# A change to a kernel

A Trainium2 kernel in raw Bass. Each change is traced through the code before it is run; then its result is given, and at the end why.

## The inputs

From the reference program:

~~~python
D_MODEL = 2048
BATCH = 1
SEQ = 512
DEPTH = 1
DEC_BATCH = 8
DEC_SEQ = 8
PAST_LEN = 4096
PAGE_SIZE = 128
HEAD_DIM = 128
N_Q_HEADS = 8
N_KV_HEADS = 2
ATTN_W = N_Q_HEADS * HEAD_DIM
KV_W = N_KV_HEADS * HEAD_DIM
LRU_W = D_MODEL // 2
N_LRU_BLOCKS = 8
LRU_BLOCK = LRU_W // N_LRU_BLOCKS
CONV_W = 4
LRU_C = 8.0
MIX_W = ATTN_W + LRU_W
IN_W = ATTN_W + 2 * KV_W + 2 * LRU_W
D_FF = 4 * D_MODEL
WINDOW = 128
ATTN_BLOCK = WINDOW
N_BUCKETS = 32
MAX_DISTANCE = 128
N_META = 16
EPS = 1e-6
kernel_name = "hymba_griffin_swa_sink_hybrid_step"
_drawn_inputs = setup_inputs
def setup_inputs(seed: int = 0) -> dict:
    key = jax.random.key(seed)
    ks = jax.random.split(key, 32)
    f32 = jnp.float32
    def nrm(k, shape, scale):
        return jax.random.normal(k, shape, f32) * scale
    kv_buf = min(WINDOW, PAST_LEN)
    u = jax.random.uniform(ks[15], (DEPTH, LRU_W), f32, 0.9, 0.999)
    a0 = u ** (1.0 / LRU_C)
    lru_lambda = jnp.log(a0) - jnp.log1p(-a0)
    return {
        "x_prompt": nrm(ks[0], (BATCH, SEQ, D_MODEL), 1.0),
        "x_sample": nrm(ks[1], (DEC_BATCH, DEC_SEQ, D_MODEL), 1.0),
        "cache_k_win": nrm(ks[2], (DEPTH, DEC_BATCH, kv_buf, N_KV_HEADS, HEAD_DIM), 1.0),
        "cache_v_win": nrm(ks[3], (DEPTH, DEC_BATCH, kv_buf, N_KV_HEADS, HEAD_DIM), 1.0),
        "state_conv": nrm(ks[4], (DEPTH, DEC_BATCH, CONV_W - 1, LRU_W), 1.0),
        "state_lru": nrm(ks[5], (DEPTH, DEC_BATCH, LRU_W), 0.5),
        "meta_tokens": nrm(ks[6], (N_META, D_MODEL), 1.0),
        "norm_mix_g": 1.0 + nrm(ks[7], (DEPTH, D_MODEL), 0.02),
        "w_in": nrm(ks[8], (DEPTH, D_MODEL, IN_W), D_MODEL ** -0.5),
        "conv_w": nrm(ks[9], (DEPTH, CONV_W, LRU_W), CONV_W ** -0.5),
        "conv_b": nrm(ks[10], (DEPTH, LRU_W), 0.01),
        "w_gate_a": nrm(ks[11], (DEPTH, N_LRU_BLOCKS, LRU_BLOCK, LRU_BLOCK), LRU_BLOCK ** -0.5),
        "b_gate_a": nrm(ks[12], (DEPTH, LRU_W), 0.01),
        "w_gate_x": nrm(ks[13], (DEPTH, N_LRU_BLOCKS, LRU_BLOCK, LRU_BLOCK), LRU_BLOCK ** -0.5),
        "b_gate_x": nrm(ks[14], (DEPTH, LRU_W), 0.01),
        "lru_lambda": lru_lambda,
        "attn_sinks": nrm(ks[16], (DEPTH, N_Q_HEADS), 1.0),
        "rel_bias": nrm(ks[17], (N_BUCKETS, N_Q_HEADS), 0.5),
        "attn_out_g": 1.0 + nrm(ks[18], (DEPTH, ATTN_W), 0.02),
        "rec_out_g": 1.0 + nrm(ks[19], (DEPTH, LRU_W), 0.02),
        "w_out": nrm(ks[20], (DEPTH, MIX_W, D_MODEL), MIX_W ** -0.5),
        "norm_mlp_g": 1.0 + nrm(ks[21], (DEPTH, D_MODEL), 0.02),
        "w_up": nrm(ks[22], (DEPTH, D_MODEL, D_FF), D_MODEL ** -0.5),
        "w_down": nrm(ks[23], (DEPTH, D_FF, D_MODEL), D_FF ** -0.5),
        "final_norm_g": 1.0 + nrm(ks[24], (D_MODEL,), 0.02),
    }
def setup_inputs(seed=0):
    import zlib
    import numpy as np
    out = dict(_drawn_inputs(seed))
    spreads = {}
    factors = {'b_gate_a': 24.069,
     'b_gate_x': 8.0,
     'attn_sinks': 8.0,
     'attn_out_g': 72.186,
     'rec_out_g': 68.452,
     'norm_mlp_g': 13.315,
     'final_norm_g': 22.616}
    for name, (base, spread) in spreads.items():
        noise = np.random.default_rng([zlib.crc32(name.encode()), seed]).standard_normal(out[name].shape)
        drawn = base * np.exp(spread * noise) if base else spread * noise
        out[name] = __import__('jax').numpy.asarray(drawn.astype(out[name].dtype))
    for name, factor in factors.items():
        out[name] = (out[name] * factor).astype(out[name].dtype)
    return out
~~~

## The kernel

This version passes the check below. Parts that the changes do not touch are left out, as marked.

~~~python
from contextlib import ExitStack
import numpy as np
import concourse.bass as bass
from concourse import mybir
F32 = mybir.dt.float32
F32R = mybir.dt.float32r
ALU = mybir.AluOpType
ACT = mybir.ActivationFunctionType
AX = mybir.AxisListType
P = 128
D_MODEL = 2048
SEQ = 512
# ... lines 13 to 25 left out
EPS = 1e-6
TP = META + SEQ
TS = DEC_B * DEC_T
# ... lines 29 to 31 left out
HA = TA // 2
KT = D_MODEL // P
BANK = 512
# ... lines 35 to 51 left out
NORM_HALF = [(0, HA), (HA, HA)]
# ... lines 53 to 70 left out
UP = D_FF // (2 * P)
DEPTH = KT // 2
DOWN = UP + DEPTH - 1
TILES2 = UP + DOWN
QSLOTS = DEPTH + 1
HW = HA
CW = 4 * HW
def window(v):
    if v < UP:
        return list(range(DEPTH))
    t = v - UP
    return list(range(max(0, t - DEPTH + 1), min(t + 1, UP)))
# ... lines 83 to 86 left out
def quad_at(v, j):
    return UP_SLOT[j] if v < UP else (DEPTH - 1 + j) % QSLOTS
def quad_number(v, j):
    return j if v < UP else DEPTH + j
# ... lines 91 to 97 stand in the diff
W_AT = [0]
for _v in range(TILES2):
# ... lines 100 to 106 stand in the diff
X3_SLOT = 4
def before(v):
    return max(w for w in range(v) if w not in PLAIN)
# ... lines 110 to 113 left out
HOMES = 11
HOME = []
for _v in range(TILES2):
    _t = _v - UP
    if 1 <= _t <= 3:
        HOME.append(1 + _t)
    elif _t > UP:
        HOME.append(5 + _t - UP - 1)
    else:
        HOME.append(_v % 2)
def stores_before(v):
    return sum(HOME[w] == HOME[v] for w in range(min(v, 2 * UP - 1)) if not UP <= w < FIRST_SEEDED)
def added_before(v):
    return sum(HOME[w] == HOME[v] for w in range(UP, min(v, FIRST_SEEDED)))
def loads_upto(v):
    return sum(HOME[w] == HOME[v] for w in range(FIRST_SEEDED, v + 1))
def norm_blocks(cols):
    c0, width = cols
    n = width // P
    return [c0 + t * P for t in range(n)] + [c0 + width - P], width - n * P
# ... lines 134 to 139 left out
        self.eng, self.sem, self.base, self.k = eng, sem, 0, 0
# ... lines 141 to 148 left out
def hymba_layer(nc, weights, x_t, params, consts, rel_bias, onehot, gy_mask, w_gates, cache_kt, cache_v,
# ... lines 150 to 152 left out
    hid_dram = nc.dram_tensor("hid_dram", [UP, P, CW], F32, kind="Internal").ap()
    hid_s = nc.dram_tensor("hid_s", [len(SUMMED), P, CW], F32, kind="Internal").ap()
    h_dram = nc.dram_tensor("h_dram", [DEPTH, P, CW], F32, kind="Internal").ap()
# ... lines 156 to 158 left out
    def region(size):
        at = top[0]
        top[0] = at + (size + 31) // 32 * 32
        return at
    def sb(name, shape, dt, offset):
        return nc.alloc_sbuf_tensor_at(name, [P] + shape, dt, offset=offset)
    def small(name, shape, dt=F32):
        return sb(name, shape, dt, region(4 * int(np.prod(shape))))
    QUAD = 2 * 7 * HW * 4
    CB = CW * 4
    quads_at = region(QSLOTS * QUAD)
# ... lines 170 to 190 left out
    nrm_b = small("nrm_b", [4, 6])
    lut = small("lut", [1])
    assert top[0] <= nc.sbuf_usable_end, top[0] - nc.sbuf_usable_end
    quad = sb("quad", [QSLOTS, 2, 7, HW], F32R, quads_at)
# ... lines 195 to 197 left out
    diff_b = sb("diff_b", [4, HW], F32, quads_at + 5 * QUAD)
# ... lines 199 to 202 left out
    x3_raw = sb("x3_raw", [3, HW], F32, quads_at + X3_SLOT * QUAD + QUAD // 2)
    w_pair = sb("w_pair", [3, 2, SLAB_K, P], F32R, pairs_at)
    ramp = sb("ramp", [3, 4, HW], F32, quads_at + 6 * QUAD)
    fin = sb("fin", [3, 4, HW], F32, quads_at + 3 * QUAD)
    fin_b = sb("fin_b", [3, 4, HW], F32, quads_at + 4 * QUAD)
    fin_sq = sb("fin_sq", [4, HW], F32, stage_at + 2 * CB)
# ... lines 209 to 215 stand in the diff
        if b < 2:
            return stage[:, b, :, :]
        if b < 5:
            return ramp[:, b - 2, :, :]
        return fin[:, b - 5, :, :] if b < 8 else fin_b[:, b - 8, :, :]
# ... lines 221 to 237 left out
    ident, ones = con[:, 0, :], con[:, 1, :]
# ... lines 239 to 251 left out
    at = reg_x
# ... lines 253 to 275 left out
    ps = ctx.enter_context(nc.psum_tensor("ps", [P, 8, BANK], F32))
    def sem(name):
        return ctx.enter_context(nc.semaphore(name))
# ... lines 279 to 297 left out
    sums_ready = sem("sums_ready")
    root_ready = sem("root_ready")
    var_ready = sem("var_ready")
    diag_ready = sem("diag_ready")
    spread_ready = sem("spread_ready")
# ... lines 303 to 349 left out
    wl_ready = sem("wl_ready")
    w_summed = sem("w_summed")
    prod_done = sem("prod_done")
    evac = sem("evac")
    s1_ready = sem("s1_ready")
    p4_ready = sem("p4_ready")
# ... lines 356 to 362 left out
    home_stored = [sem(f"home_stored{i}") for i in range(2)]
    home_added = [sem(f"home_added{i}") for i in range(2 + 3)]
    base_landed = [sem(f"base_landed{i}") for i in range(HOMES)]
# ... lines 366 to 373 left out
    s_landed = [sem(f"s_landed{i}") for i in range(2)]
    diff_hi = sem("diff_hi")
# ... lines 376 to 382 stand in the diff
    y_pool_ready = sem("y_pool_ready")
    stored = sem("stored")
# ... lines 385 to 387 left out
    def col(name, i=0, n=1):
        a = COL[name][0]
        return par[:, a + i:a + i + n]
# ... lines 391 to 398 left out
    def sample(buf, at):
        return buf[:, at:at + DEC_B * SEQ_S].rearrange("p (b t) -> p b t", b=DEC_B)
# ... lines 401 to 410 left out
    def w_block(v, b):
        return blk[:, (4 * v + b) % 6, 0:len(window(v)) * P]
# ... lines 413 to 448 left out
    def blk_wait(eng, v, b):
        eng.wait_ge(blk_landed[(4 * v + b) % 6], 16 * ((4 * v + b) // 6 + 1))
    block = ctx.enter_context(nc.Block())
    @block.sync
    def _(sp):
# ... lines 454 to 481 left out
        def w_load(v, b):
            if v >= TILES2:
                return
# ... lines 485 to 491 stand in the diff
            elif g == 5:
                sp.wait_ge(slab_used, SLABS)
            n = P * P * len(window(v))
            at = W_AT[v] + b * n
            sp.dma_start(w_block(v, b), w_mlp[at:at + n].rearrange("(p n) -> p n", p=P)).then_inc(blk_landed[g % 6], 16)
        def home_flat(v):
            return home(v).rearrange("p b n -> p (b n)")
        def store_hid(v):
            sp.wait_ge(hid_squared, v + 1)
            sp.dma_start(hid_dram[v], home_flat(v)).then_inc(home_stored[HOME[v]], 16)
        def store_sum(v):
            sp.wait_ge(evac, EV[v + 1])
            sp.dma_start(h_dram[(v - UP) % DEPTH], home_flat(v)).then_inc(home_stored[HOME[v]], 16)
        def base_load(v):
# ... lines 506 to 508 left out
            else:
                w = v - DEPTH
                if w < FIRST_SEEDED:
                    sp.wait_ge(home_added[HOME[w]], 16 * (added_before(w) + 1))
                else:
                    sp.wait_ge(home_stored[HOME[w]], 16 * (stores_before(w) + 1))
# ... lines 515 to 517 left out
        def upper_load(j):
# ... lines 519 to 521 left out
            sp.dma_start(quad_src(n)[:, 0:3, :].rearrange("p b n -> p (b n)"), hid_dram[j, :, 0:3 * HW]).then_inc(hid_landed, 16)
# ... lines 523 to 526 left out
        def hid_load(j):
# ... lines 528 to 533 left out
            sp.wait_ge(home_stored[HOME[j]], 16 * (stores_before(j) + 1))
            if j not in SUMMED:
                sp.dma_start(quad_src(n).rearrange("p b n -> p (b n)"), hid_dram[j]).then_inc(hid_landed, 16)
                return
            sp.dma_start(quad_src(n)[:, 0:3, :].rearrange("p b n -> p (b n)"), hid_dram[j, :, 0:3 * HW]).then_inc(hid_landed, 16)
# ... lines 539 to 541 left out
            sp.wait_ge(s_stored, 16 * (k + 1))
            sp.dma_start(diff_buf(n).rearrange("p b n -> p (b n)"), hid_s[k]).then_inc(s_landed[j % 2], 16)
        for b in range(4):
# ... lines 545 to 551 stand in the diff
                for b in (0, 1):
                    w_load(v + 2, b)
                sp.wait_ge(prod_done, PD[UP])
                sums_load(2)
                continue
            if v == 2 * UP - 1:
                sp.wait_ge(prod_done, PD[v])
                for t in (1, 2, 3):
                    base_load(2 * UP + t)
            if v == 2 * UP:
# ... lines 562 to 567 stand in the diff
                w_load(v + 1, 2)
                if v >= 1:
                    store_hid(v - 1)
            if FIRST_SEEDED - 1 <= v < 2 * UP and HOME[v + 1] < 2:
                base_load(v + 1)
            if v > UP:
                w_load(v + 1, 2)
            if v == UP - 1:
                sp.wait_ge(prod_done, PD[UP - 1] + 3)
                sp.dma_start(x3_raw[:, :, :], hid_dram[0:3, :, 3 * HW:CW].rearrange("j p n -> p j n")).then_inc(x3_landed, 16)
            w_load(v + 1, 3)
# ... lines 579 to 586 left out
            w_load(v + 2, 0)
            w_load(v + 2, 1)
            if v == UP + 1:
                hid_load(3)
            if v == UP + 1:
                store_hid(UP - 1)
            if v - 1 in SUMMED:
# ... lines 594 to 608 stand in the diff
            if b < 2:
                sp.wait_ge(home_stored[b], 16 * sum(HOME[w] == b for w in range(2 * UP - 1) if not UP <= w < FIRST_SEEDED))
            sp.wait_ge(home_added[b], 16 * sum(HOME[w] == b for w in range(UP, FIRST_SEEDED)))
        sp.wait_ge(stored, 16 * (2 + 16 + 3))
    @block.tensor
    def _(pe):
        def products(slot, k, buf, kk, first, last, meta=False):
# ... lines 616 to 618 left out
            for part, (w, lo) in enumerate(((wh, 0), (wh, 1), (wl, 0))):
                for half in range(2):
                    ins = nc.tensor.matmul(ps[:, banks[half], 0:width], w,
                                           act_tile(lo, kk)[:, c0 + half * width:c0 + (half + 1) * width],
# ... lines 623 to 650 left out
        def spread_half(src, bank):
            nc.tensor.matmul(ps[:, bank, 0:HW], ones, src, start=True, stop=True).then_inc(spread_ready, 1)
# ... lines 653 to 825 left out
        token_sums(acc, bank=4)
# ... lines 827 to 848 left out
        def bank_free(v, i):
# ... lines 850 to 862 left out
            else:
                at = {1: 1, 3: 2, 4: 4, 5: 5, 6: EVACS[v - 1]}[i]
# ... lines 865 to 915 left out
        def plain_unit(v):
            quads = window(v)
            for i, (k, f) in enumerate(((0, 0), (0, 1), (1, 1), (1, 0))):
# ... lines 919 to 936 left out
                ins.then_inc(prod_done, 1)
        def unit(v):
# ... lines 939 to 941 left out
            if v in PLAIN:
                plain_unit(v)
                return
            quads = window(v)
            newest = quad_number(v, quads[-1])
            for i in range(7):
                bank_free(v, i)
                pe.wait_ge(wl_ready, PD[v] + i + 1)
# ... lines 950 to 953 left out
                product(v, i, quads, True, True)
                if v == 1 and i == 0:
                    pe.wait_ge(diag_ready, 4)
                    spread_half(acc[:, 0:HW], 7)
# ... lines 958 to 986 stand in the diff
            act.wait_ge(raw_landed[slot % RAW], s * 8 + (16 - 8 * (slot % RAW)))
            if free:
                act.wait_ge(slab_used, s - (RING - 1))
            nc.scalar.activation(w_hi[slot][:, :, :], w_raw[:, slot % RAW, :].rearrange("p (k n) -> p k n", k=SLAB_K),
                                 ACT.Copy).then_inc(hi_ready, 1)
        def root(n, blocks=5, at=nrm):
            act.wait_ge(var_ready, n + 1)
            nc.scalar.activation(at[:, 0, 0:blocks], at[:, 1, 0:blocks], ACT.Sqrt).then_inc(root_ready, 1)
# ... lines 995 to 997 left out
        def x_high(k):
            nc.scalar.activation(act_tile(0, k)[:, :], x_raw[:, k, :], ACT.Copy, scale=col("g_mix", k))\
                .then_inc(xhi_ready, 1)
        def square_x(k):
            if k >= 3:
                act.wait_ge(x_added, k - 2)
            nc.scalar.activation(acc[:, :] if k == 0 else sq[:, k % 2, :], x_raw[:, k, :], ACT.Square).then_inc(x_squared, 1)
# ... lines 1005 to 1023 left out
        def tap0(n):
            act.wait_ge(group_out, n * 2 + 1)
            act.wait_ge(hist_ready, n + 1)
            nc.scalar.activation(xc[:, :], xp[:, 0:LT], ACT.Identity, bias=dcol("conv_b", n),
                                 scale=dcol("conv_w", n)).then_inc(tap0_ready, 1)
# ... lines 1029 to 1045 left out
        def gates(n):
# ... lines 1047 to 1056 left out
            nc.scalar.activation(t_a[:, :], t_a[:, :], ACT.Tanh, bias=sp2[:, bass.ds(n, 1)],
                                 scale=sp2[:, bass.ds(n, 1)]).then_inc(tau_ready, 1)
# ... lines 1059 to 1203 left out
        def store_h(j):
            act.wait_ge(e21_ready, j + 1)
            at = h_dram[j] if isinstance(j, int) else h_dram[bass.ds(j, 1)].rearrange("o p c -> (o p) c")
# ... lines 1207 to 1209 left out
        def gain_h(n):
# ... lines 1211 to 1213 left out
            nc.scalar.activation(quad_src(n)[:, 0:4:3, :], halves(h_tile(2 * n)), ACT.Copy,
                                 scale=col("g_mlp", 2 * n)).then_inc(u_ready, 1)
            nc.scalar.activation(quad_src(n)[:, 1:3, :], halves(h_tile(2 * n + 1)), ACT.Copy,
                                 scale=col("g_mlp", 2 * n + 1)).then_inc(u_ready, 1)
# ... lines 1218 to 1229 left out
        def quad_high(n):
# ... lines 1231 to 1248 left out
            else:
# ... lines 1250 to 1252 left out
                elif n <= DEPTH + 2:
                    act.wait_ge(prod_done, PD[UP - 1] + 3)
                else:
                    act.wait_ge(prod_done, PD[UP if n <= 2 * DEPTH else UP + n - DEPTH - 1])
            if EARLY <= n < DEPTH:
                nc.scalar.activation(quad[:, quad_slot(n), 0, 0, :], h_tile(2 * n)[:, 0:HW], ACT.Copy,
                                     scale=col("g_mlp", 2 * n))
                nc.scalar.activation(quad[:, quad_slot(n), 0, 1:3, :], halves(h_tile(2 * n + 1)), ACT.Copy,
                                     scale=col("g_mlp", 2 * n + 1)).then_inc(quad_hi, 1)
                return
            nc.scalar.activation(quad[:, quad_slot(n), 0, 0:3, :], quad_src(n)[:, 0:3, :], ACT.Copy).then_inc(quad_hi, 1)
        def diff_high(n):
# ... lines 1265 to 1268 left out
            if n == EARLY:
                act.wait_ge(rec_head, 2)
            if n in (DEPTH + 1, DEPTH + 2):
# ... lines 1272 to 1278 stand in the diff
                act.wait_ge(prod_done, o - 2)
            else:
                act.wait_ge(slab_used, SLABS - 3 + [0, 1, 3][i])
            if v in PLAIN:
                blk_wait(act, v, i)
            elif i in (0, 1, 6):
                blk_wait(act, v, {0: 0, 1: 3, 6: 2}[i])
# ... lines 1286 to 1291 stand in the diff
                act.wait_ge(base_landed[HOME[v]], 16 * loads_upto(v))
            if i == 2:
                act.wait_ge(p4_ready, STRASSEN[v])
            else:
                act.wait_ge(evac, EV[v - 1] + {1: 1, 5: 5, 6: EVACS[v - 1]}[i])
            nc.scalar.activation(ps[:, i, 0:HW], home(v)[:, {1: 0, 2: 3, 5: 2, 6: 1}[i], :], ACT.Copy,
                                 scale=1.0 if i in (1, 2) else -1.0).then_inc(seeded, 1)
        def square_hid(u):
            act.wait_ge(relu_ready, u + 1)
            nc.scalar.activation(home(u), home(u), ACT.Square).then_inc(hid_squared, 1)
        def first_product(v):
            act.wait_ge(prod_done, PD[v] + 1)
            if v >= 1:
                act.wait_ge(evac, EV[before(v)] + 2)
            nc.scalar.activation(part[:, 0, :], ps[:, 0, 0:HW], ACT.Copy).then_inc(s1_ready, 1)
        def fourth_product(v):
            act.wait_ge(prod_done, PD[v] + 3)
            if v >= 1:
                act.wait_ge(evac, EV[before(v)] + 4)
            nc.scalar.activation(part[:, 1, :], ps[:, 2, 0:HW], ACT.Copy).then_inc(p4_ready, 1)
        def x3_high():
            act.wait_ge(x3_landed, 16)
            nc.scalar.activation(quad[:, X3_SLOT, 0, 0:3, :], x3_raw[:, :, :], ACT.Copy).then_inc(x3_hi, 1)
        def plain_copy(v):
            act.wait_ge(prod_done, PD[v] + 4)
            home_free(act, v)
            nc.scalar.activation(home(v)[:, 0, :], ps[:, plain_bank(v), 0:HW], ACT.Copy).then_inc(plain_copied, 1)
# ... lines 1319 to 1333 left out
        def unit(v):
            if v in PLAIN:
# ... lines 1336 to 1342 stand in the diff
            if 2 <= v <= UP:
# ... lines 1344 to 1351 stand in the diff
            if v == 1:
                square_hid(0)
            if n is not None:
# ... lines 1355 to 1362 stand in the diff
                seed(v + 1, 2)
            w_round(v + 1, 1)
            if v == UP - 1:
                x3_high()
            if more:
# ... lines 1368 to 1372 left out
            if 2 * UP <= v < 2 * UP + 4:
                gain_fin(v - 2 * UP)
# ... lines 1375 to 1428 left out
        root(3)
        store_h(7)
        w_round(1, 2)
        def fin_square(f):
            v = 2 * UP - 1 + f
            act.wait_ge(evac, EV[v + 1])
            if f == 0:
                act.wait_ge(diff_lo, DEPTH + UP)
                nc.scalar.activation(fin_acc[:, :, :], home(v), ACT.Square).then_inc(fin_squared, 1)
            else:
                if f > 1:
                    act.wait_ge(fin_added, f - 1)
                nc.scalar.activation(fin_sq[:, :, :], home(v), ACT.Square).then_inc(fin_squared, 1)
        def gain_fin(f):
            v = 2 * UP - 1 + f
            act.wait_ge(fin_squared, f + 1)
            p = (f - 1) % DEPTH
            nc.scalar.activation(home(v)[:, 0:4:3, :], home(v)[:, 0:4:3, :], ACT.Copy, scale=col("g_fin", 2 * p))\
# ... lines 1447 to 1465 stand in the diff
        def w_low(s, slot, free=True):
            pool.wait_ge(raw_landed[slot % RAW], s * 8 + (16 - 8 * (slot % RAW)))
# ... lines 1468 to 1470 left out
            nc.gpsimd.tensor_tensor(w_lo[slot][:, :, :], w_raw[:, slot % RAW, :].rearrange("p (k n) -> p k n", k=SLAB_K),
                                    w_hi[slot][:, :, :].bitcast(F32), ALU.subtract).then_inc(lo_ready, 1)
# ... lines 1473 to 1554 left out
        def add_h(m, slot):
# ... lines 1556 to 1559 left out
            else:
                pool.wait_ge(h_added, m)
                nc.gpsimd.tensor_tensor(acc[:, META:T], acc[:, META:T], sq[:, slot, META:T], ALU.add).then_inc(h_added, 1)
# ... lines 1563 to 1575 left out
        for u in range(UP, FIRST_SEEDED):
            pool.wait_ge(evac, EV[u + 1])
            if u in PLAIN:
                pool.wait_ge(plain_copied, u - UP + 1)
            if UP < u < UP + 4:
# ... lines 1581 to 1588 stand in the diff
                nc.gpsimd.tensor_tensor(y, y, r, ALU.mult).then_inc(y_pool_ready, 1)
    @block.vector
    def _(dve):
        step = Steps(dve, dve_step)
        v = nc.vector
        def diagonals(n, features, cols=NORM_ALL, bank=7, at=nrm, dst=diag, meanwhile=None):
            starts, rest = norm_blocks(cols)
            nb = len(starts)
            full = (nb - 1) * P
            root, var, r, a = (at[:, i, 0:nb] for i in range(4))
            dve.wait_ge(sums_ready, n + 1)
            v.tensor_scalar(var, ps[:, bank, BANK - 8:BANK - 8 + nb], 1.0 / features, EPS, ALU.mult, ALU.add)\
                .then_inc(var_ready, 1)
            if meanwhile is not None:
                meanwhile()
            dve.wait_ge(var_ready, n + 1)
            dve.wait_ge(root_ready, n + 1)
            step(v.reciprocal(r, root))
# ... lines 1607 to 1664 left out
        diagonals(0, D_MODEL, NORM_X, meanwhile=lambda: slab_low(4))
# ... lines 1666 to 1742 left out
        step.base, step.k = first_base + NB * STEPS_REC, 0
# ... lines 1744 to 1839 left out
        def quad_diff(n):
# ... lines 1841 to 1850 left out
            v.tensor_tensor(d[:, 0:2, :], a1122, a21.to_broadcast([P, 2, HW]), ALU.subtract).then_inc(diff_ready, 1)
            dve.wait_ge(diff_ready, diffs_before(n) + 1)
            v.scalar_tensor_tensor(d[:, 2, :], d[:, 1, :], -1.0, a11, ALU.mult, ALU.subtract).then_inc(diff_ready, 1)
            dve.wait_ge(diff_ready, diffs_before(n) + 2)
            v.scalar_tensor_tensor(d[:, 3, :], a12, -1.0, d[:, 2, :], ALU.mult, ALU.subtract).then_inc(diff_ready, 1)
        def quad_low(n):
# ... lines 1857 to 1859 left out
            if EARLY <= n < DEPTH:
                hi, lo = (quad[:, quad_slot(n), i] for i in range(2))
                v.scalar_tensor_tensor(lo[:, 0, :], h_tile(2 * n)[:, 0:HW], col("g_mlp", 2 * n), hi[:, 0, :].bitcast(F32),
                                       ALU.mult, ALU.subtract)
                v.scalar_tensor_tensor(lo[:, 1:3, :], halves(h_tile(2 * n + 1)), col("g_mlp", 2 * n + 1),
                                       hi[:, 1:3, :].bitcast(F32), ALU.mult, ALU.subtract).then_inc(quad_lo, 1)
                return
            v.tensor_tensor(quad[:, quad_slot(n), 1, 0:3, :], quad_src(n)[:, 0:3, :], quad[:, quad_slot(n), 0, 0:3, :].bitcast(F32), ALU.subtract)\
                .then_inc(quad_lo, 1)
        def diff_low(n):
            dve.wait_ge(diff_hi, n + 1)
# ... lines 1871 to 1884 stand in the diff
                                (w_block(u, 3), w_t2[:, 0:len(window(u)) * P], w_block(u, 3), None),
                                (w_block(u, 1), w_block(u, 1), w_block(u, 2), None)][k]
            if waits is not None:
                blk_wait(dve, u, waits)
            if u == 0 and k == 1:
                dve.wait_ge(slab_used, SLABS - 2)
            if k in (0, 2):
                dve.wait_ge(wl_ready, PD[u] + 1 + k // 2)
            if k in (1, 2):
                dve.wait_ge(w_summed, 4 * STRASSEN[u] + k)
            v.tensor_tensor(dst, a, b, ALU.add).then_inc(w_summed, 1)
# ... lines 1896 to 1920 left out
        def bank(i):
# ... lines 1922 to 1986 left out
        def unit(u):
# ... lines 1988 to 2014 left out
            evac_c22(u)
            if u - 1 in SUMMED:
# ... lines 2017 to 2026 stand in the diff
                w_sum(u + 1, 2)
                evac_c21(u)
# ... lines 2029 to 2033 left out
            if EVACS[u] == 7:
# ... lines 2035 to 2038 left out
            w_sum(u + 1, 2)
            w_rest(u + 1, 2)
# ... lines 2041 to 2056 stand in the diff
        diagonals(2, LRU_W, NORM_ALL, bank=4)
        add_scaled(1, 1, h_tile(1), h_half)
        spread_out(2, rn_att, NORM_ALL)
# ... lines 2060 to 2141 left out
        diagonals(3, D_MODEL, dst=acc)
# ... lines 2143 to 2147 left out
        dve.wait_ge(h_stored, 48 * DEPTH)
        evac_u3(0)
        evac_c22(0)
# ... lines 2151 to 2192 stand in the diff
    if n < exact:
        return n
    large = exact + int(np.float32(np.log(np.float32(n) / exact)) / np.float32(np.log(WINDOW / exact)) * (BUCKETS - exact))
# ... lines 2196 to 2200 left out
def kernel(x_prompt, x_sample, cache_k_win, cache_v_win, state_conv, state_lru, meta_tokens, norm_mix_g, w_in, conv_w,
# ... lines 2202 to 2205 left out
    A = np.asarray
# ... lines 2207 to 2236 left out
    xs = A(x_sample).reshape(TS, D_MODEL)
# ... lines 2238 to 2294 left out
~~~

## The check

Each version is built for the chip and then run in the instruction-level simulator with its race detector on. The run must end, and the outputs must be finite and agree with the reference within bounds. A version can fail by a data race, a semaphore race, a deadlock, NaN or inf, wrong values, a read of memory that it has not written, or a refusal by the build. The simulator fills memory that was never written with NaN and refuses most reads of bytes that still belong to an earlier tile.

## Change 1, to the kernel above

~~~diff
--- before.py
+++ after.py
@@ -91,7 +91,7 @@
 SUMMED = range(1, DEPTH + 1)
 def diffs_before(n):
     return 3 * (n - sum(DEPTH + j < n for j in SUMMED))
-FIN_BANKS = [(3, 1), (7, 5)]
+FIN_BANKS = [(6, 6), (0, 2)]
 X_OPERAND = [0, 1, 2, 5, 4, 3, 6]
 SEEDED = [1, 2, 5, 6]
 W_FREED = [5, 6, 7, 3]
@@ -100,7 +100,10 @@
     W_AT.append(W_AT[-1] + 4 * P * P * len(window(_v)))
 PLAIN = (UP, UP + 1, UP + 2)
 FIRST_SEEDED = UP + DEPTH
-EVACS = [2 if _v in PLAIN else 7 if _v < UP or _v >= 2 * UP - 1 else 6 for _v in range(TILES2)]
+FIRST_END = TILES2 - 3
+X3_END_SLOT = 6
+END_SLOTS = (7, 8)
+EVACS = [0 if _v >= FIRST_END else 2 if _v in PLAIN else 7 if _v < UP or _v >= 2 * UP - 1 else 6 for _v in range(TILES2)]
 EV = [sum(EVACS[:_v]) for _v in range(TILES2 + 1)]
 PD = [sum(4 if _w in PLAIN else 7 for _w in range(_v)) for _v in range(TILES2 + 1)]
 STRASSEN = [sum(_w not in PLAIN for _w in range(_v)) for _v in range(TILES2 + 1)]
@@ -209,7 +212,11 @@
     fin_acc = sb("fin_acc", [4, HW], F32, stage_at + 3 * CB)
     fin_diag = sb("fin_diag", [2, HW], F32, quads_at + 5 * QUAD)
     fin_sum = sb("fin_sum", [2, HW], F32, quads_at + 5 * QUAD + 4 * HW * 4)
-    fin_last = sb("fin_last", [4, HW], F32, quads_at + 5 * QUAD + 6 * HW * 4)
+    end_sq = sb("end_sq", [3, 2, HW], F32, quads_at + 5 * QUAD + 6 * HW * 4)
+    x3_end_raw = sb("x3_end_raw", [3, HW], F32, quads_at + X3_END_SLOT * QUAD + QUAD // 2)
+    end_w = [sb("end_w0", [4, 2, 3, P], F32R, quads_at + END_SLOTS[0] * QUAD),
+             sb("end_w1", [4, 2, 2, P], F32R, quads_at + END_SLOTS[1] * QUAD),
+             sb("end_w2", [4, 2, 1, P], F32R, quads_at + END_SLOTS[1] * QUAD + 16 * P * 4)]
     fin_rb = sb("fin_rb", [2, HW], F32, quads_at + 5 * QUAD + 2 * HW * 4)
     def home(v):
         b = HOME[v]
@@ -376,7 +383,17 @@
     diff_lo = sem("diff_lo")
     fin_squared = sem("fin_squared")
     fin_added = sem("fin_added")
-    fin_summed = sem("fin_summed")
+    end_wh = sem("end_wh")
+    end_wl = sem("end_wl")
+    end_done = sem("end_done")
+    end_evac = sem("end_evac")
+    end_fixed = sem("end_fixed")
+    end_squared = sem("end_squared")
+    end_added = sem("end_added")
+    end_gained = sem("end_gained")
+    x3_end_landed = sem("x3_end_landed")
+    x3_end_hi = sem("x3_end_hi")
+    x3_end_lo = sem("x3_end_lo")
     fin_scaled = sem("fin_scaled")
     fin_rb_ready = sem("fin_rb_ready")
     y_ready = sem("y_ready")
@@ -485,7 +502,10 @@
             g = 4 * v + b
             if g >= 6:
                 vo, bo = divmod(g - 6, 4)
-                sp.wait_ge(wl_ready, PD[vo] + (bo + 1 if vo in PLAIN else W_FREED[bo]))
+                if vo >= FIRST_END:
+                    sp.wait_ge(end_wl, 4 * (vo - FIRST_END) + bo + 1)
+                else:
+                    sp.wait_ge(wl_ready, PD[vo] + (bo + 1 if vo in PLAIN else W_FREED[bo]))
             elif g == 3:
                 sp.wait_ge(hi_ready, SLABS)
                 sp.wait_ge(lo_ready, SLABS)
@@ -545,7 +565,7 @@
             w_load(0, b)
         w_load(1, 0)
         w_load(1, 1)
-        for v in range(TILES2):
+        for v in range(FIRST_END):
             if v == UP:
                 for b in (2, 3):
                     w_load(v + 1, b)
@@ -562,6 +582,12 @@
                 sp.wait_ge(prod_done, PD[v])
                 for t in (4, 5, 6):
                     base_load(2 * UP + t)
+            if v == FIRST_END - 2:
+                sp.wait_ge(prod_done, PD[v])
+                for j in (UP - 3, UP - 2, UP - 1):
+                    sp.wait_ge(home_stored[HOME[j]], 16 * (stores_before(j) + 1))
+                sp.dma_start(x3_end_raw[:, :, :], hid_dram[UP - 3:UP, :, 3 * HW:CW].rearrange("j p n -> p j n"))\
+                    .then_inc(x3_end_landed, 16)
             if FIRST_SEEDED < v <= 2 * UP - 1:
                 store_sum(v - 1)
             if v < UP:
@@ -594,15 +620,19 @@
                 k = SUMMED.index(v - 1)
                 sp.wait_ge(s_summed, 3 * k + 3)
                 sp.dma_start(hid_s[k], diff[:, :, :].rearrange("p b n -> p (b n)")).then_inc(s_stored, 16)
+        for b in (2, 3):
+            w_load(FIRST_END + 1, b)
+        for b in range(4):
+            w_load(FIRST_END + 2, b)
         def y_store(half, f):
             b = 2 * half
             sp.dma_start(y_t[(f - 1) % DEPTH, :, b:b + 2, :], home(2 * UP - 1 + f)[:, b:b + 2, :]).then_inc(stored, 16)
-        for half, f in ((1, 3), (1, 4), (1, 5), (1, 0), (1, 6), (1, 7), (1, 1), (0, 3), (0, 4), (1, 2), (0, 5), (0, 0),
-                        (0, 6), (0, 1), (0, 7), (0, 2)):
+        for half, f in ((0, 3), (0, 4), (0, 0), (0, 5), (0, 1), (0, 2), (0, 6), (0, 7), (1, 3), (1, 4), (1, 0), (1, 5),
+                        (1, 6), (1, 1), (1, 7), (1, 2)):
             if f < 3:
-                sp.wait_ge(y_pool_ready, (1 - half) * 3 + f + 1)
-            else:
-                sp.wait_ge(y_ready, (1 - half) * 5 + f - 2)
+                sp.wait_ge(y_pool_ready, half * 3 + f + 1)
+            else:
+                sp.wait_ge(y_ready, half * 5 + f - 2)
             y_store(half, f)
         sp.wait_ge(h_stored, 48 * DEPTH)
         for b in range(2 + 3):
@@ -958,29 +988,81 @@
                 if v == 1 and i == 2:
                     pe.wait_ge(rb_ready, 4)
                     spread_half(acc[:, HW:TA], 7)
-        for v in range(TILES2):
+        for v in range(FIRST_END):
             unit(v)
         def column_sums(src, half, opens=False):
             for t, c in enumerate(norm_blocks(NORM_HALF[0])[0]):
-                at = BANK - 8 + 3 * (1 - half) + t
+                at = BANK - 8 + 3 * half + t
                 ins = nc.tensor.matmul(ps[:, 7, at:at + 1], src[:, c:c + P], ones[:, 0:1], start=opens and t == 0, stop=True,
                                        skip_group_check=True)
             return ins
-        pe.wait_ge(fin_squared, 8)
-        column_sums(fin_last[:, 0, :], 0, True)
-        pe.wait_ge(fin_summed, 1)
-        column_sums(fin_sum[:, 0, :], 0)
+        def end_block(v, half, i):
+            e, quads = v - FIRST_END, window(v)
+            k, f = ((0, 0), (0, 1), (1, 1), (1, 0))[i]
+            if half:
+                if k == 0:
+                    pe.wait_ge(end_evac, e + 1)
+                if v == FIRST_END and i == 0:
+                    pe.wait_ge(x3_end_lo, 1)
+            else:
+                if k == 0 and e == 0 and f == 0:
+                    pe.wait_ge(s1_ready, STRASSEN[FIRST_END])
+                elif k == 0 and e == 1 and f == 0:
+                    pe.wait_ge(p4_ready, STRASSEN[FIRST_END])
+                elif k == 0:
+                    pe.wait_ge(evac, EV[FIRST_END - 1] + {1: 1, 3: 2, 4: 4, 5: 5}[2 * e + f])
+                pe.wait_ge(end_wl, 4 * e + i + 1)
+            bank = 2 * e + (1 - f if half else f)
+            for j in quads:
+                if k == 0 and half == 1:
+                    xs = [quad[:, X3_END_SLOT, lo, j - (UP - 3), :] for lo in range(2)]
+                else:
+                    xs = [quad[:, quad_at(v, j), lo, k + k * half, :] for lo in range(2)]
+                for step, (w, lo) in enumerate(((0, 0), (0, 1), (1, 0))):
+                    ins = nc.tensor.matmul(ps[:, bank, 0:HW], end_w[e][:, i, w, j - quads[0], :], xs[lo],
+                                           start=k == 0 and j == quads[0] and step == 0,
+                                           stop=k == 1 and j == quads[-1] and step == 2)
+            if i == 3 or (i == 2 and half and v == TILES2 - 1):
+                ins.then_inc(end_done, 1)
+        def end_spread(half):
+            pe.wait_ge(diag_ready, 5 + half)
+            if half:
+                pe.wait_ge(end_evac, 4)
+            else:
+                pe.wait_ge(evac, EV[FIRST_END])
+            spread_half(fin_diag[:, half, :], FIN_BANKS[half][0])
+            if half:
+                pe.wait_ge(end_evac, 5)
+                spread_half(fin_diag[:, half, :], FIN_BANKS[half][1])
+        for v in range(FIRST_END, TILES2):
+            for i in range(4):
+                end_block(v, 0, i)
+        for i in range(4):
+            end_block(FIRST_END, 1, i)
+            if i == 1:
+                pe.wait_ge(end_added, 2)
+                column_sums(fin_sum[:, 0, :], 0, True)
+                pe.wait_ge(end_squared, 2)
+                column_sums(end_sq[:, 1, 0, :], 0)
+                column_sums(end_sq[:, 1, 1, :], 0)
+                pe.wait_ge(end_squared, 3)
+                column_sums(end_sq[:, 2, 0, :], 0)
+                column_sums(end_sq[:, 2, 1, :], 0).then_inc(sums_ready, 1)
+        end_spread(0)
+        for i in range(4):
+            end_block(FIRST_END + 1, 1, i)
+        for i in range(4):
+            end_block(FIRST_END + 2, 1, i)
+        pe.wait_ge(end_added, 4)
         column_sums(fin_sum[:, 1, :], 1)
-        pe.wait_ge(fin_squared, 9)
-        column_sums(fin_last[:, 2, :], 1)
-        pe.wait_ge(fin_squared, 10)
-        column_sums(fin_last[:, 3, :], 1)
-        pe.wait_ge(fin_squared, 11)
-        column_sums(fin_last[:, 1, :], 0).then_inc(sums_ready, 1)
-        for half in (1, 0):
-            pe.wait_ge(diag_ready, 6 - half)
-            for bank in FIN_BANKS[half]:
-                spread_half(fin_diag[:, half, :], bank)
+        pe.wait_ge(end_squared, 5)
+        column_sums(end_sq[:, 1, 0, :], 1)
+        column_sums(end_sq[:, 1, 1, :], 1)
+        pe.wait_ge(end_squared, 6)
+        column_sums(end_sq[:, 2, 0, :], 1)
+        pe.wait_ge(end_squared, 7)
+        column_sums(end_sq[:, 2, 1, :], 1).then_inc(sums_ready, 1)
+        end_spread(1)
     @block.scalar
     def _(act):
         def w_high(s, slot, free=True):
@@ -1272,7 +1354,7 @@
                 act.wait_ge(prod_done, PD[UP])
             nc.scalar.activation(quad[:, quad_slot(n), 0, 3:7, :], diff_buf(n), ACT.Copy).then_inc(diff_hi, 1)
         def w_round(v, i):
-            if v >= TILES2:
+            if v >= FIRST_END:
                 return
             o = PD[v] + i
             if o >= 3:
@@ -1286,6 +1368,11 @@
             else:
                 act.wait_ge(w_summed, 4 * STRASSEN[v] + {4: 1, 3: 2, 2: 3, 5: 4}[i])
             nc.scalar.activation(w_half(v, i, 0), w_operand(v, i), ACT.Copy).then_inc(wh_ready, 1)
+        def end_round(v, b):
+            act.wait_ge(prod_done, PD[FIRST_END - 1 if v == FIRST_END else FIRST_END])
+            blk_wait(act, v, b)
+            nc.scalar.activation(end_w[v - FIRST_END][:, b, 0, :, :], w_block(v, b).rearrange("p (k n) -> p k n", n=P), ACT.Copy)\
+                .then_inc(end_wh, 1)
         def seed(v, i):
             k = SEEDED.index(i)
             if k == 0:
@@ -1336,7 +1423,7 @@
                 plain_unit(v)
                 return
             n = quad_formed(v)
-            more = FIRST_SEEDED <= v + 1 < TILES2
+            more = FIRST_SEEDED <= v + 1 < FIRST_END
             first_product(v)
             w_round(v, 3)
             w_round(v, 4)
@@ -1344,8 +1431,6 @@
                 square_hid(v - 1)
             if upper_formed(v) is not None:
                 quad_high(n)
-            if v == TILES2 - 1:
-                fin_square(6)
             w_round(v, 5)
             fourth_product(v)
             w_round(v, 6)
@@ -1355,8 +1440,11 @@
                 diff_high(n)
             if v == UP - 1:
                 quad_high(DEPTH + 1)
-            if 2 * UP <= v < TILES2 - 1:
+            if v >= 2 * UP:
                 fin_square(v - 2 * UP)
+            if v == FIRST_END - 1:
+                for b in range(4):
+                    end_round(FIRST_END, b)
             w_round(v + 1, 0)
             if more:
                 seed(v + 1, 1)
@@ -1447,19 +1535,59 @@
                 .then_inc(fin_scaled, 1)
             nc.scalar.activation(home(v)[:, 1:3, :], home(v)[:, 1:3, :], ACT.Copy, scale=col("g_fin", 2 * p + 1))\
                 .then_inc(fin_scaled, 1)
-        for v in range(1, TILES2):
+        def x3_end_high():
+            act.wait_ge(x3_end_landed, 16)
+            nc.scalar.activation(quad[:, X3_END_SLOT, 0, 0:3, :], x3_end_raw[:, :, :], ACT.Copy).then_inc(x3_end_hi, 1)
+        def end_square(v, half):
+            e, b = v - FIRST_END, 2 * half
+            act.wait_ge(end_evac, 3 * half + e + 1)
+            if half:
+                act.wait_ge(sums_ready, 5)
+            if half and v == TILES2 - 1:
+                nc.scalar.activation(end_sq[:, e, 0, :], home(v)[:, b, :], ACT.Square).then_inc(end_squared, 1)
+                act.wait_ge(end_evac, 7)
+                nc.scalar.activation(end_sq[:, e, 1, :], home(v)[:, b + 1, :], ACT.Square).then_inc(end_squared, 1)
+                return
+            nc.scalar.activation(end_sq[:, e, :, :], home(v)[:, b:b + 2, :], ACT.Square).then_inc(end_squared, 1)
+        def end_gain(v, half):
+            act.wait_ge(end_squared, 3 * half + v - FIRST_END + 1)
+            p, b = (v - UP) % DEPTH, 2 * half
+            for k in range(2):
+                ins = nc.scalar.activation(home(v)[:, b + k, :], home(v)[:, b + k, :], ACT.Copy,
+                                           scale=col("g_fin", 2 * p + (0, 1, 1, 0)[b + k]))
+            ins.then_inc(end_gained, 1)
+        def end_root(half):
+            act.wait_ge(var_ready, 5 + half)
+            c = 3 * half
+            nc.scalar.activation(nrm_b[:, 0, c:c + 3], nrm_b[:, 1, c:c + 3], ACT.Sqrt).then_inc(root_ready, 1)
+        def end_rb(half):
+            act.wait_ge(spread_ready, 6 + 2 * half)
+            nc.scalar.activation(fin_rb[:, half, :], ps[:, FIN_BANKS[half][1], 0:HW], ACT.Copy).then_inc(fin_rb_ready, 1)
+        for v in range(1, FIRST_END):
             unit(v)
+        for b in range(4):
+            end_round(FIRST_END + 1, b)
+        for b in range(2):
+            end_round(FIRST_END + 2, b)
+        fin_square(4)
+        for b in range(2, 4):
+            end_round(FIRST_END + 2, b)
+        x3_end_high()
+        end_square(FIRST_END, 0)
         gain_fin(4)
-        gain_fin(5)
-        v = TILES2 - 1
-        for b, at in ((0, 1), (2, 5), (3, 6), (1, 7)):
-            act.wait_ge(evac, EV[v] + at)
-            nc.scalar.activation(fin_last[:, b, :], home(v)[:, b, :], ACT.Square).then_inc(fin_squared, 1)
-        root(4, 6, nrm_b)
-        gain_fin(6)
-        for half in (1, 0):
-            act.wait_ge(spread_ready, 9 - 2 * half)
-            nc.scalar.activation(fin_rb[:, half, :], ps[:, FIN_BANKS[half][1], 0:HW], ACT.Copy).then_inc(fin_rb_ready, 1)
+        end_square(FIRST_END + 1, 0)
+        end_gain(FIRST_END, 0)
+        end_square(FIRST_END + 2, 0)
+        end_root(0)
+        end_gain(FIRST_END + 1, 0)
+        end_rb(0)
+        end_square(FIRST_END, 1)
+        end_gain(FIRST_END, 1)
+        end_square(FIRST_END + 1, 1)
+        end_square(FIRST_END + 2, 1)
+        end_root(1)
+        end_gain(FIRST_END + 1, 1)
+        end_rb(1)
     @block.gpsimd
     def _(pool):
         step = Steps(pool, pool_step)
@@ -1581,8 +1709,8 @@
                 pool.wait_ge(prod_done, PD[UP + 3] + 3 * (u - UP) - 2)
             pool.dma_start(h_dram[u - UP], home(u).rearrange("p b n -> p (b n)"), accum_op=ALU.add).then_inc(home_added[HOME[u]], 16)
         pool.wait_ge(fin_scaled, 6)
-        for half in (1, 0):
-            pool.wait_ge(fin_rb_ready, 2 - half)
+        for half in (0, 1):
+            pool.wait_ge(fin_rb_ready, half + 1)
             r = fin_rb[:, half:half + 1, :].to_broadcast([P, 2, HW])
             for f in range(3):
                 y = home(2 * UP - 1 + f)[:, 2 * half:2 * half + 2, :]
@@ -1871,14 +1999,14 @@
             v.tensor_tensor(quad[:, quad_slot(n), 1, 3:7, :], diff_buf(n),
                             quad[:, quad_slot(n), 0, 3:7, :].bitcast(F32), ALU.subtract).then_inc(diff_lo, 1)
         def w_rest(u, i):
-            if u >= TILES2:
+            if u >= FIRST_END:
                 return
             dve.wait_ge(wh_ready, PD[u] + i + 1)
             if u == 0 and i == 1:
                 dve.wait_ge(slab_used, SLABS - 1)
             v.tensor_tensor(w_half(u, i, 1), w_operand(u, i), w_half(u, i, 0).bitcast(F32), ALU.subtract).then_inc(wl_ready, 1)
         def w_sum(u, k):
-            if u >= TILES2 or u in PLAIN:
+            if u >= FIRST_END or u in PLAIN:
                 return
             dst, a, b, waits = [(w_block(u, 0), w_block(u, 0), w_block(u, 1), 1),
                                 (w_t2[:, 0:len(window(u)) * P], w_block(u, 0), w_block(u, 2), 2),
@@ -2017,10 +2145,11 @@
                 hid_sums(u - 1)
             w_rest(u + 1, 0)
             w_sum(u + 1, 0)
-            if u == TILES2 - 1:
-                fin_add(6)
-                fin_fold()
+            if u == FIRST_END - 1:
+                end_rest(FIRST_END, 0)
             evac_c12(u)
+            if u == FIRST_END - 1:
+                end_rest(FIRST_END, 1)
             if UP < u < UP + 7:
                 w_rest(u + 1, 1)
                 w_sum(u + 1, 1)
@@ -2041,16 +2170,50 @@
             if u == UP - 1:
                 quad_low(DEPTH + 2)
             w_sum(u + 1, 3)
-            if 2 * UP < u < 2 * UP + 6:
+            if u == FIRST_END - 1:
+                end_rest(FIRST_END, 2)
+                end_rest(FIRST_END, 3)
+            if u > 2 * UP:
                 fin_add(u - 2 * UP)
         def fin_add(f):
             dve.wait_ge(fin_squared, f + 1)
             if f > 1:
                 dve.wait_ge(fin_added, f - 1)
             v.tensor_tensor(fin_acc[:, :, :], fin_acc[:, :, :], fin_sq[:, :, :], ALU.add).then_inc(fin_added, 1)
-        def fin_fold():
-            dve.wait_ge(fin_added, 6)
-            v.tensor_tensor(fin_sum[:, :, :], fin_acc[:, 0:4:2, :], fin_acc[:, 1:4:2, :], ALU.add).then_inc(fin_summed, 1)
+        def end_rest(u, b):
+            dve.wait_ge(end_wh, 4 * (u - FIRST_END) + b + 1)
+            w = end_w[u - FIRST_END]
+            v.tensor_tensor(w[:, b, 1, :, :], w_block(u, b).rearrange("p (k n) -> p k n", n=P), w[:, b, 0, :, :].bitcast(F32),
+                            ALU.subtract).then_inc(end_wl, 1)
+        def x3_end_low():
+            dve.wait_ge(x3_end_hi, 1)
+            v.tensor_tensor(quad[:, X3_END_SLOT, 1, 0:3, :], x3_end_raw[:, :, :],
+                            quad[:, X3_END_SLOT, 0, 0:3, :].bitcast(F32), ALU.subtract).then_inc(x3_end_lo, 1)
+        def end_fix(u):
+            dve.wait_ge(base_landed[HOME[u]], 16 * loads_upto(u))
+            v.tensor_tensor(home(u)[:, 3, :], home(u)[:, 3, :], home(u)[:, 2, :], ALU.subtract).then_inc(end_fixed, 1)
+        def end_out(u, half):
+            e = u - FIRST_END
+            dve.wait_ge(end_done, 3 * half + e + 1)
+            if half:
+                dve.wait_ge(end_fixed, e + 1)
+            else:
+                dve.wait_ge(base_landed[HOME[u]], 16 * loads_upto(u))
+            c, b = home(u), 2 * half
+            if half and u == TILES2 - 1:
+                v.tensor_tensor(c[:, b, :], c[:, b, :], ps[:, 2 * e, 0:HW], ALU.add).then_inc(end_evac, 1)
+                dve.wait_ge(end_done, 7)
+                v.tensor_tensor(c[:, b + 1, :], c[:, b + 1, :], ps[:, 2 * e + 1, 0:HW], ALU.add).then_inc(end_evac, 1)
+                return
+            v.tensor_tensor(c[:, b:b + 2, :], c[:, b:b + 2, :], ps[:, 2 * e:2 * e + 2, 0:HW], ALU.add).then_inc(end_evac, 1)
+        def end_add(half):
+            dve.wait_ge(end_squared, 3 * half + 1)
+            dve.wait_ge(fin_added, 4)
+            a = fin_acc[:, 2 * half:2 * half + 2, :]
+            v.tensor_tensor(a, a, end_sq[:, 0, :, :], ALU.add).then_inc(end_added, 1)
+        def end_fold(half):
+            dve.wait_ge(end_added, 2 * half + 1)
+            v.tensor_tensor(fin_sum[:, half, :], fin_acc[:, 2 * half, :], fin_acc[:, 2 * half + 1, :], ALU.add).then_inc(end_added, 1)
         dve.wait_ge(rec_lo_ready, NB)
         dve.wait_ge(h_landed[0], 16)
         add_scaled(0, None, h_tile(0), h_half)
@@ -2151,42 +2314,75 @@
         evac_c12(0)
         evac_c22_rest(0)
         evac_c21(0)
-        for u in range(1, TILES2):
+        for u in range(1, FIRST_END):
             unit(u)
-        starts, rest = norm_blocks(NORM_HALF[0])
-        root, var, r, a = (nrm_b[:, i, 0:6] for i in range(4))
-        dve.wait_ge(sums_ready, 5)
-        v.tensor_scalar(var, ps[:, 7, BANK - 8:BANK - 2], 1.0 / D_MODEL, EPS, ALU.mult, ALU.add).then_inc(var_ready, 1)
-        dve.wait_ge(var_ready, 5)
-        dve.wait_ge(root_ready, 5)
-        step(v.reciprocal(r, root))
-        step(v.scalar_tensor_tensor(a, var, -0.5, r, ALU.mult, ALU.mult))
-        step(v.tensor_tensor(a, a, r, ALU.mult))
-        step(v.scalar_tensor_tensor(r, a, 1.5, r, ALU.add, ALU.mult))
-        for half in (1, 0):
-            k = 3 * (1 - half)
-            v.tensor_tensor(fin_diag[:, half, 2 * P:HW], ident[:, P - rest:P], r[:, k + 2:k + 3].to_broadcast([P, rest]), ALU.mult)
+        def end_norm(half):
+            starts, rest = norm_blocks(NORM_HALF[0])
+            k = 3 * half
+            root, var, r, a = (nrm_b[:, i, k:k + 3] for i in range(4))
+            at = BANK - 8 + k
+            dve.wait_ge(sums_ready, 5 + half)
+            v.tensor_scalar(var, ps[:, 7, at:at + 3], 1.0 / D_MODEL, EPS, ALU.mult, ALU.add).then_inc(var_ready, 1)
+            dve.wait_ge(var_ready, 5 + half)
+            dve.wait_ge(root_ready, 5 + half)
+            step(v.reciprocal(r, root))
+            step(v.scalar_tensor_tensor(a, var, -0.5, r, ALU.mult, ALU.mult))
+            step(v.tensor_tensor(a, a, r, ALU.mult))
+            step(v.scalar_tensor_tensor(r, a, 1.5, r, ALU.add, ALU.mult))
+            v.tensor_tensor(fin_diag[:, half, 2 * P:HW], ident[:, P - rest:P], r[:, 2:3].to_broadcast([P, rest]), ALU.mult)
             v.tensor_tensor(fin_diag[:, half, 0:2 * P].rearrange("p (b n) -> p b n", n=P),
                             ident.rearrange("p (o n) -> p o n", o=1).to_broadcast([P, 2, P]),
-                            r[:, k:k + 2].rearrange("p (b o) -> p b o", o=1).to_broadcast([P, 2, P]),
+                            r[:, 0:2].rearrange("p (b o) -> p b o", o=1).to_broadcast([P, 2, P]),
                             ALU.mult).then_inc(diag_ready, 1)
-        for half in (1, 0):
-            bank = FIN_BANKS[half][0]
-            dve.wait_ge(spread_ready, 8 - 2 * half)
-            r = ps[:, bank:bank + 1, 0:HW]
-            for f in range(3, 8):
-                y = home(2 * UP - 1 + f)
-                if f < 7:
-                    if half == 1:
-                        dve.wait_ge(fin_scaled, 2 * f + 2)
-                    yh = y[:, 2 * half:2 * half + 2, :]
-                    v.tensor_tensor(yh, yh, r.to_broadcast([P, 2, HW]), ALU.mult).then_inc(y_ready, 1)
-                    continue
-                for b in range(2):
-                    k = 2 * half + b
-                    ins = v.scalar_tensor_tensor(y[:, k, :], y[:, k, :], col("g_fin", 2 * (DEPTH - 2) + (0, 1, 1, 0)[k]),
-                                                 ps[:, bank, 0:HW], ALU.mult, ALU.mult)
-                ins.then_inc(y_ready, 1)
+        def y_out(half, f):
+            u, b, bank = 2 * UP - 1 + f, 2 * half, FIN_BANKS[half][0]
+            if half:
+                dve.wait_ge(spread_ready, 7)
+            else:
+                dve.wait_ge(fin_rb_ready, 1)
+            y = home(u)
+            if f < 7:
+                if u < FIRST_END:
+                    dve.wait_ge(fin_scaled, 2 * f + 2)
+                else:
+                    dve.wait_ge(end_gained, 2 * half + u - FIRST_END + 1)
+                yh = y[:, b:b + 2, :]
+                v.tensor_tensor(yh, yh, ps[:, bank:bank + 1, 0:HW].to_broadcast([P, 2, HW]), ALU.mult).then_inc(y_ready, 1)
+                return
+            for k in (b, b + 1):
+                ins = v.scalar_tensor_tensor(y[:, k, :], y[:, k, :], col("g_fin", 2 * (DEPTH - 2) + (0, 1, 1, 0)[k]),
+                                             ps[:, bank, 0:HW], ALU.mult, ALU.mult)
+            ins.then_inc(y_ready, 1)
+        for b in range(4):
+            end_rest(FIRST_END + 1, b)
+        for b in range(2):
+            end_rest(FIRST_END + 2, b)
+        end_fix(FIRST_END)
+        fin_add(4)
+        for b in range(2, 4):
+            end_rest(FIRST_END + 2, b)
+        end_out(FIRST_END, 0)
+        x3_end_low()
+        end_fix(FIRST_END + 1)
+        end_fix(FIRST_END + 2)
+        end_add(0)
+        end_out(FIRST_END + 1, 0)
+        end_fold(0)
+        end_out(FIRST_END + 2, 0)
+        end_norm(0)
+        end_out(FIRST_END, 1)
+        y_out(0, 3)
+        y_out(0, 4)
+        end_add(1)
+        y_out(0, 5)
+        end_fold(1)
+        end_out(FIRST_END + 1, 1)
+        end_out(FIRST_END + 2, 1)
+        y_out(0, 6)
+        end_norm(1)
+        y_out(0, 7)
+        for f in range(3, 8):
+            y_out(1, f)
     return ctx
 def _rel_bucket(n):
     exact = BUCKETS // 2
~~~

### Trace

1. Hunks in diff order.
- `FIN_BANKS` becomes (6,6),(0,2). `FIRST_END` = 68, X3 slot 6 and end slots 7, 8; `EVACS` is 0 for 68..70.
- SBUF views: `end_sq` in quad 5, `x3_end_raw` in quad 6, `end_w` in quads 7 and 8.
- Semaphores: `fin_summed` goes, eleven `end_*`/`x3_end_*` come.
- sp: `w_load` waits on `end_wl` for the last tiles; loop ends at 67; x3 load at 66; six tail loads; y stores half 0 first.
- PE: tiles 68..70 become plain products per half, with column sums and spreads between.
- ACT: `end_round`, squares, gains, roots, `end_rb`; seeding stops at 67.
- Pool: halves in order 0, 1.
- DVE: `end_rest`, `end_fix`, `end_out`, folds, two norms, `y_out`.

2. Constants. UP = 32, DEPTH = 8, TILES2 = 71, HW = 296, QUAD = 16576 bytes. `window(68)` = 29..31, `window(69)` = 30, 31, `window(70)` = 31. `quad_at` puts 29, 30, 31 in slots 0, 1, 2. Slots 3..8 hold j = 23..28, last used at v = 62..67. `fin` and `fin_b` (14208 bytes each) are quads 3 and 4. Quad 5 holds 12 HW rows, 14208 bytes. `end_w0` is 4*2*3*128*4 = 12288; `end_w1` is 8192 and `end_w2` starts at 16*128*4 = 8192, ending at 12288. No new view leaves its slot.

3. Are the slots free when written? `x3_end_raw` waits for `PD[66]`; j = 26 is last read at v = 65. `end_round(68)` waits for `PD[67]`, j = 27 last at 66. Tiles 69 and 70 wait for `PD[68]`, j = 28 last at 67. `x3_end_high` follows those on ACT. Quad 5 (j = 25, last at 64) is touched only after later evacuations. Each reuse has its wait.

4. Who writes the x3 bytes? `hid_dram[UP - 3:UP, :, 3 * HW:CW]` is block 3 of 29..31, after three `home_stored` waits. `x3_end_low` writes in place over the raw half, after `x3_end_hi`; PE waits for `x3_end_lo` 1 at its first half-1 block. Index `k + k * half` gives quad block 0, 1, or 2, and block 3 comes from x3. That matches `quad_src`, where blocks 0 and 3 are one tile's halves and 1 and 2 the other's.

5. Weight loads. sp at v = 66 issues (68,0),(68,1); at 67 (68,2),(68,3),(69,0),(69,1); then the tail six. (69,0) is g = 276, predecessor 270 = (67,2): `PD[67] + 7`. (69,2): predecessor (68,0), `end_wl` 1. (70,0): (68,2), 3. (70,3): g = 283, predecessor 277 = (69,1), 6. `end_rest` raises `end_wl` in exactly that order, and follows ACT's read through `end_wh`. Could ACT stall? `end_round(70,2)` needs `end_wl` 5, from `end_rest(69,0)`, which needs `end_wh` 5, already posted. Could DVE stall at `end_rest(68,0)` before `evac_c12(67)`? ACT needs `fourth_product(67)` and `fin_square(3)`, which depend on product 2, `evac` of 66 and `fin_added` 2. The counted order of `wl_ready` puts `w_rest(67,6)` earlier on DVE. There is no cycle.

6. PSUM banks, half 0: bank 2e+f. Bank 0 waits `s1_ready` at `STRASSEN[68]` = 65, bank 2 `p4_ready` 65, banks 1, 3, 4, 5 the 1st, 2nd, 4th, 5th evacuation of 67, the same table as `bank_free`. Start is at k = 0's first matmul, stop at k = 1's last, one group per bank. Half 1 waits `end_evac` e+1 before rewriting; banks are 2e+(1-f), so block 2 is f = 1 and block 3 is f = 0, as the gain index (0,1,1,0) says.

7. `end_done`: 1, 2, 3, then 4, 5, then 6 at i = 2 and 7 at i = 3 of tile 70. DVE adds bank 4 after 6 and bank 5 after 7, so the read of bank 4 never meets PE's writes to bank 5. `end_evac` runs 1..7 in the matching DVE order.

8. Bank 7. The first `column_sums` opens with start and clears the bank's bits, as the Trainium skill's PSUM page describes; the other columns overwrite first, then accumulate. Half 1 uses columns 507..509, still clear. Does PE write bank 7 while DVE reads half 0? PE waits `end_added` 4, issued after `end_norm(0)`, which itself waited for `var_ready` 5. Closed.

9. Spreads. Old code waits show five earlier `spread_ready`. New: 6 (bank 6), 7 (bank 0 after `end_evac` 4), 8 (bank 2 after `end_evac` 5). Bank 6 has two readers, ACT and DVE, which the PSUM page counts as a collision even read against read. `y_out(0, ...)` waits `fin_rb_ready` 1, after ACT's copy. Half 1 uses banks 0 and 2 separately.

10. Squares. f = 0 in `fin_acc`, 1..4 by `fin_add`; `end_add` needs `fin_added` 4 and adds tile 68; tiles 69 and 70 go straight to PE. Is `end_sq` overwritten early? Half 1 waits `sums_ready` 5, behind `end_added` 2 and both PE reads. `end_added` counts 1, 2, 3, 4; `end_squared` 1..7. `fin_sq` for f = 4 waits `fin_added` 3. All eight tiles are counted once per half.

11. Tail deadlock walk. DVE `end_out(68,0)` → ACT `end_square` → `end_add(0)` → `end_fold(0)` → PE sums after i = 1 → `sums_ready` 5 → `end_norm(0)`, `end_root(0)` → PE finishes blocks i = 2, 3 without DVE → `end_spread(0)` → `end_rb(0)` → `end_out(68,1)`, `y_out`. ACT's `end_square(68,1)` needs `end_evac` 4, which DVE issues before `y_out(0,3)`. Half 1: `end_norm(1)` waits `sums_ready` 6, needing `end_squared` 7, needing `end_evac` 7, already passed on DVE. It ends.

12. Outputs. `end_gained` is 1, 2, 3, 4 for (68,0),(69,0),(68,1),(69,1), matching `2 * half + u - FIRST_END + 1`. Tile 70 has no gain; its read after write is carried by `end_evac` → square → sums → diag → spread. p = 36 % 8 = 4 agrees with `(f - 1) % DEPTH` at f = 5. sp's thresholds half*5+f-2 and half*3+f+1 follow DVE's and Pool's order. `stored` totals are unchanged.

13. Is `end_fix` the right completion? Bases come from 60..62, which use six evacuations. The removed `fin_last` table had block 2 ready at 5 and block 3 at 6, so the seventh-evacuation form finishes block 3 after block 2. Subtracting block 2 fits that, but the lines of that evacuation and its sign are left out. `end_fixed` orders it before `end_out(u, 1)`.

14. Weighing. No fault appears in the printed lines. The riskiest new access is the pair of readers of bank 6, closed by `dve.wait_ge(fin_rb_ready, 1)`; the residual doubt is the omitted algebra behind `end_fix`. The forecast is that the check passes.

Verdict before the run: it passes the check (chance of passing: 88 in 100).

### Result

The version passed the check.

## Why change 1 passed

A near version failed with a data race:

~~~text
PsumBankConflict: PSUM bank conflict (core 0): DVE READ(ps) and the earlier Activation READ(ps) both use PSUM bank 6, partitions 0-31, and nothing orders them: the earlier instruction is Activation instruction #1292 and engine DVE is only synchronized with Activation instructions through #1289.
Prior Instruction I-18925 : ACT Activation wait:S[spread_ready]>=6 out=[dt.float32@fin_rb_88_set:[[576, 128], [1, 288]]] in=[dt.float32@ps_set+3072:[[4096, 128], [1, 288]], 0, 1, 0] func=ActivationFunctionType.Copy  update:S[fin_rb_ready]++1
[cut]
~~~

From that version to this one:

~~~diff
--- before.py
+++ after.py
@@ -92,5 +92,5 @@
 def diffs_before(n):
     return 3 * (n - sum(DEPTH + j < n for j in SUMMED))
-FIN_BANKS = [6, 0]
+FIN_BANKS = [(6, 6), (0, 2)]
 X_OPERAND = [0, 1, 2, 5, 4, 3, 6]
 SEEDED = [1, 2, 5, 6]
@@ -1031,5 +1031,8 @@
             else:
                 pe.wait_ge(evac, EV[FIRST_END])
-            spread_half(fin_diag[:, half, :], FIN_BANKS[half])
+            spread_half(fin_diag[:, half, :], FIN_BANKS[half][0])
+            if half:
+                pe.wait_ge(end_evac, 5)
+                spread_half(fin_diag[:, half, :], FIN_BANKS[half][1])
         for v in range(FIRST_END, TILES2):
             for i in range(4):
@@ -1559,6 +1562,6 @@
             nc.scalar.activation(nrm_b[:, 0, c:c + 3], nrm_b[:, 1, c:c + 3], ACT.Sqrt).then_inc(root_ready, 1)
         def end_rb(half):
-            act.wait_ge(spread_ready, 6 + half)
-            nc.scalar.activation(fin_rb[:, half, :], ps[:, FIN_BANKS[half], 0:HW], ACT.Copy).then_inc(fin_rb_ready, 1)
+            act.wait_ge(spread_ready, 6 + 2 * half)
+            nc.scalar.activation(fin_rb[:, half, :], ps[:, FIN_BANKS[half][1], 0:HW], ACT.Copy).then_inc(fin_rb_ready, 1)
         for v in range(1, FIRST_END):
             unit(v)
@@ -2333,6 +2336,9 @@
                             ALU.mult).then_inc(diag_ready, 1)
         def y_out(half, f):
-            u, b, bank = 2 * UP - 1 + f, 2 * half, FIN_BANKS[half]
-            dve.wait_ge(spread_ready, 6 + half)
+            u, b, bank = 2 * UP - 1 + f, 2 * half, FIN_BANKS[half][0]
+            if half:
+                dve.wait_ge(spread_ready, 7)
+            else:
+                dve.wait_ge(fin_rb_ready, 1)
             y = home(u)
             if f < 7:
~~~

The easiest place to break is the final scaling, where ACT copies the spread scale out of PSUM in `end_rb` and DVE multiplies by it in `y_out`. The deciding rule is on the Trainium skill's PSUM page: two engines may not use one bank and 32-partition quadrant at once, reads against reads included. The checker's message applies the same rule.

The near version had `FIN_BANKS = [6, 0]`, and both engines waited for `spread_ready` at `6 + half`. One increment released both. The message names the ACT read at `ps_set+3072`, bank 6, waiting `S[spread_ready]>=6`, and a DVE read synchronized only through #1289, short of #1292.

In this version half 0 still shares bank 6, but `dve.wait_ge(fin_rb_ready, 1)` holds DVE until ACT's copy has incremented that semaphore at completion. Half 1 is separated instead: `(0, 2)` gives DVE bank 0 at `spread_ready` 7 and ACT bank 2 at 8. The second spread waits `end_evac` 5, so tile 69's sums in bank 2 are already read. The near version's half 1 shared bank 0 under one wait; the run stopped earlier, so that pair is not run.

By the skill page the unordered reads would risk `PSUM_COLLISION` on trn2. The simulator's pass settles nothing about the chip.

The trace in hindsight. Step 9 decided it: it names bank 6's two readers, the read-against-read rule, and the `fin_rb_ready` wait. Step 2 is false in "HW = 296": the message's `[1, 288]` and stride 576 = 2 * 288 for `fin_rb` give HW 288. Hence "QUAD = 16576 bytes" should be 2 * 7 * 288 * 4 = 16128, and "14208 bytes" should be 12 * 288 * 4 = 13824. Its finding survives: 13824 and 12288 fit in 16128. Step 13 rested on left-out evacuation lines, and step 9's five earlier spreads and step 5's `w_rest(67,6)` order partly did. The pass settles the `end_fix` doubt for the checked inputs.

To carry over. When a change has two engines read one PSUM result after the same increment, check that the reads are ordered with each other or use different banks, because read against read in one bank and quadrant also collides.
